# A change to a kernel

A Trainium2 kernel in raw Bass. Each change is traced through the code before it is run; then its result is given, and at the end why.

## The inputs

From the reference program:

~~~python
D_MODEL = 1024
BATCH = 1
SEQ = 256
DEPTH = 2
D_MIX = D_MODEL
DN_HEADS = 4
DN_HEAD_DIM = 128
DN_WIDTH = DN_HEADS * DN_HEAD_DIM
DN_CONV = 4
CHUNK = 64
SC_WIDTH = D_MIX - DN_WIDTH
SC_GROUPS = 4
SC_GROUP_DIM = SC_WIDTH // SC_GROUPS
SC_CONV = 3
D_FF = ((8 * D_MODEL + 3 * 256 - 1) // (3 * 256)) * 256
W_IN_COLS = 4 * DN_WIDTH + 2 * DN_HEADS + 3 * SC_WIDTH
EPS = 1e-6
SSM_WIDTH = 512
SSM_GROUP = 16
SSM_GROUPS = SSM_WIDTH // SSM_GROUP
SSM_STATE = 64
LOG_DT_MIN = math.log(1e-3)
LOG_DT_MAX = math.log(1e-1)
ATTN_HEADS = 8
HEAD_DIM = 64
ATTN_WIDTH = ATTN_HEADS * HEAD_DIM
Q_BLOCK = 128
D_FF_2 = 2816
FFN_RES = 0.5
N_SUB = 3
RMS_EPS = 1e-6
IN_WIDTH = SSM_WIDTH + 3 * ATTN_WIDTH + ATTN_HEADS + 2 * D_MODEL
_drawn_inputs = setup_inputs
def setup_inputs(seed=0):
    out = dict(first_inputs(seed))
    for name, value in second_inputs(seed + 1).items():
        if name != "x":
            out[name + "_2"] = value
    return out
def setup_inputs(seed=0):
    import zlib
    import numpy as np
    out = dict(_drawn_inputs(seed))
    spreads = {}
    factors = {'dn_norm_g': 4.811,
     'sc_norm_g': 3.056,
     'norm2_g': 2.866,
     'final_norm_g': 2.678,
     'mod_b_2': 2.916,
     'norm_pre_2': 4.31,
     'norm_post_2': 5.662,
     'ssm_a_re_2': 64.0,
     'ssm_a_im_2': 25.024,
     'ssm_log_dt_2': 200.0,
     'ssm_b_re_2': 34.872,
     'ssm_b_im_2': 34.504,
     'ssm_c_re_2': 200.0,
     'ssm_c_im_2': 200.0}
    for name, (base, spread) in spreads.items():
        noise = np.random.default_rng([zlib.crc32(name.encode()), seed]).standard_normal(out[name].shape)
        drawn = base * np.exp(spread * noise) if base else spread * noise
        out[name] = __import__('jax').numpy.asarray(drawn.astype(out[name].dtype))
    for name, factor in factors.items():
        out[name] = (out[name] * factor).astype(out[name].dtype)
    return out
~~~

## The kernel

This version passes the check below. Parts that the changes do not touch are left out, as marked.

~~~python
from contextlib import ExitStack
import numpy as np
import concourse.bass as bass
from concourse import mybir
F32 = mybir.dt.float32
F32R = mybir.dt.float32r
ALU = mybir.AluOpType
ACT = mybir.ActivationFunctionType
AX = mybir.AxisListType
P = 128
T = 256
TT = T // P
# ... lines 13 to 16 left out
HEADS, HD = 4, 128
# ... lines 18 to 21 left out
FT = 2816 // P
# ... lines 23 to 39 left out
        out.append(("down", j))
        out += [("gu", k) for k in (2 * j + 4, 2 * j + 5) if k < FT]
    return out
FIRST = (
# ... lines 44 to 50 stand in the diff
     ("nsum", 2), ("lvt", 6), ("nroot", 2), ("pair", 7), ("lvx", 6), ("nrow", 2), ("scan", 0),
     ("out", 0), ("nsum", 3), ("nroot", 3), ("out", 1), ("nrow", 3), ("out", 2), ("dsplit", 0)]
    + [("out", k) for k in range(3, DT - 1)] + [("acc", 1), ("norm", 1)]
    + ffn_order()[:10] + [("grow", 0)] + ffn_order()[10:] + [("acc", 0)]
# ... lines 55 to 71 left out
SECOND = (
    [("pre", 0)]
    + [s for k, step in enumerate(ffn_order()) for s in
# ... lines 75 to 114 left out
def numbered():
    n = dict(split=0, pair=0, stat=0, turn=0, bank=0, row=0, h=0, g=0, gt=0, gu=0, sq=0, x=0, y=0, mod=0)
    out = []
    for B, L, kind, i in STEPS:
# ... lines 119 to 126 left out
        n["h"] += {"norm": 8, "pre": 8, "aout": 2}.get(kind, 4 if (kind, i) in (("hout", 3), ("nrow", 3)) else 0)
# ... lines 128 to 136 left out
def columns(sizes):
    at, out = 0, {}
    for name, n in sizes:
        out[name] = (at, at + n)
        at += n
    return out, at
P1, N1 = columns([("norm1", 8), ("norm2", 8), ("conv", 12 * TAPS), ("sconv", 4 * STAPS), ("dn_g", 1), ("sc_g", 4),
# ... lines 144 to 150 stand in the diff
    with ExitStack() as ctx:
        def sb(name, shape, dt=F32):
            return ctx.enter_context(nc.sbuf_tensor(name, shape, dt))
        def ps(name, shape):
# ... lines 155 to 174 left out
        con = sb("con", [P, NC])
# ... lines 176 to 187 left out
        works = ps("works", [P, 4, 512])
        work = [works[:, i, :] for i in range(4)]
# ... lines 190 to 194 left out
        def c_(name, lo=0, hi=None):
            return view(con, PC, name, lo, hi)
        def p1_(L, name, lo=0, hi=None):
            return view(par1[:, L, :], P1, name, lo, hi)
        def p2_(L, name, lo=0, hi=None):
# ... lines 200 to 216 left out
        ident, triu, ones = c_("ident"), c_("triu"), c_("ones")
        triu_ones = con[:, PC["triu"][0]:PC["ones"][1]]
        def carve(whole, sizes, limit):
            cols, n = columns(sizes)
            assert n <= limit, (n, limit)
            return {k: whole[:, a:b] for k, (a, b) in cols.items()}
        A = carve(mx, [("q", 1024), ("k", 1024), ("v", 1024), ("rawp", 2 * 2 * 259), ("y", 1024), ("th", 1024),
                       ("z", 1024), ("scp", 4 * 258), ("sc", 1024), ("dec", 1024), ("lt", 1024), ("qk", 1024),
                       ("xt", 1024), ("x", 1024), ("lts", 1024), ("t", 1024), ("kd", 1024),
                       ("small", 204)], MXN)
# ... lines 227 to 238 stand in the diff
                                ("ea", 4), ("g", 8), ("gc", 16), ("eg", 8), ("ekd", 8), ("d", 8), ("bke", 8),
                                ("sp", 8), ("ngc", 8), ("rt", 32), ("rs", 32)], 204)
        def cols_of(a, b, part):
            return a.rearrange("p r (g e b) -> p r g e b", e=2, b=b)[:, :, :, part, :]
# ... lines 243 to 262 left out
        s2 = carve(Bx["small"], [("A", 24), ("B", 24)] + [(k, 16) for k in
# ... lines 264 to 269 left out
        (s_pe_stat, s_sq_done, s_hf_done, s_hhi_done, s_hlo_done, s_gate_th, s_hid_done,
         s_ghi_done, s_glo_done, s_x_done, s_y_scaled, s_mod_sb, s_c_th, s_csil_done, s_pe_crow, s_crow_done,
         s_glu_done, s_dve_self,
# ... lines 273 to 280 stand in the diff
         s_tab_sin, s_pe_bu, s_z_sum, s_z_in, s_wv_done, s_s_sum, s_pe_y, s_g_in, s_g_tanh,
         s_pe_f, s_f_dve, s_f_act, s_lf_done, s_pe_ck, s_cm_done, s_pe_vt, s_vt_sb, s_pe_sc,
         s_wide_sb, s_hfa_done, s_masks_done, s_cl_done, s_bu_half, s_part_zero, s_pe_part, s_part_sb, s_cum_zero, s_y_out, s_nm_done, s_p_exp, s_p_norm, s_pe_pt, s_pt_sb, s_pe_at, s_pads, s_dt_done) = (
            sem(n) for n in """pe_stat sq_done hf_done hhi_done hlo_done gate_th hid_done ghi_done glo_done
# ... lines 285 to 292 stand in the diff
            tab_sin pe_bu z_sum z_in wv_done s_sum pe_y g_in g_tanh
            pe_f f_dve f_act lf_done pe_ck cm_done pe_vt vt_sb pe_sc wide_sb hfa_done masks_done cl_done bu_half part_zero pe_part part_sb cum_zero y_out nm_done p_exp p_norm
            pe_pt pt_sb pe_at pads dt_done""".split())
# ... lines 296 to 303 left out
        for B, L, kind, i, n in NUMBERED:
# ... lines 305 to 314 left out
        chunk_of_unit = [c for c, (kind, _) in enumerate(chunks) if kind == "split" for _ in range(2)]
        chunk_of_mod = {n - 1: c for c, (kind, n) in enumerate(chunks) if kind == "mod"}
        mod_of_side = {k: m for m, k in SIDE_OF.items()}
        xs_of_mod, seen = {}, 0
        for B, L, kind, i, n in NUMBERED:
# ... lines 320 to 369 left out
        def _(pe):
            mm, tr = nc.tensor.matmul, nc.tensor.transpose
# ... lines 372 to 427 left out
            def heads(c):
                return [(h, c * HEADS + h, slice(h * P, (h + 1) * P)) for h in range(HEADS)]
            pe.wait_ge(con_in, 16)
            pe.wait_ge(p1_ld, 16)
            for B, L, kind, i, n in NUMBERED:
# ... lines 433 to 551 left out
                elif kind in ("gates", "flog"):
                    pe.wait_ge(s_hhi_done, n["h"])
                    dst = work[0] if kind == "gates" else turned
# ... lines 555 to 559 left out
                elif kind in ("gsum", "fsum"):
                    pe.wait_ge(s_part_sb, 4 * (2 * (B - 1) + L + 1))
                    dst = work[0] if kind == "gsum" else turned
# ... lines 563 to 565 left out
                elif kind == "decay":
                    pe.wait_ge(s_gates_done, L + 1)
                    mm(work[1][:, 0:8], triu, sm["g"], start=True, stop=True)
                    mm(work[1][:, 8:16], ones, sm["g"], start=True, stop=True).then_inc(s_pe_gc, 1)
# ... lines 570 to 574 left out
                elif kind == "nsum":
                    if i == 2:
                        pe.wait_ge(s_vb_done, 8 * (L + 1))
# ... lines 578 to 586 left out
                elif kind == "nrow":
# ... lines 588 to 590 left out
                    for j, dst in enumerate((work[2], work[3]) if i == 3 else (stat, turned)):
                        for e in range(2):
                            for c in range(TT):
                                k = 8 * i + 4 * j + 2 * e + c
                                last = mm(dst[:, e * T + c * P:e * T + c * P + P],
                                          sm["rs"][:, k:k + 1].to_broadcast([P, P]), ident, start=True, stop=True)
                        last.then_inc(s_pe_nrow, 1)
                elif kind == "kk":
                    pe.wait_ge(s_qk_ready, 4 * L + 2)
                    pe.wait_ge(s_gc_sb, L + 1)
                    for c in range(TT):
                        for h, r, cols in heads(c):
                            kc = kT[:, h, c * P:(c + 1) * P]
                            last = mm(work[c][:, cols], kc, kc, start=True, stop=True)
                        last.then_inc(s_pe_kk, 1)
                elif kind == "kq":
# ... lines 607 to 609 left out
                    for c in range(TT):
                        for h, r, cols in heads(c):
                            last = mm(work[2 + c][:, cols], kT[:, h, c * P:(c + 1) * P], qT[:, h, c * P:(c + 1) * P],
                                      start=True, stop=True)
                        last.then_inc(s_pe_kq, 1)
                elif kind in ("tokk", "tokv"):
                    if kind == "tokk":
                        pe.wait_ge(s_qk_ready, 4 * (L + 1))
                    else:
                        pe.wait_ge(s_silu_done, 6 * (L + 1))
                        pe.wait_ge(s_kd_done, 8 * (L + 1))
                    for c, dst in enumerate((stat, turned)):
# ... lines 622 to 677 stand in the diff
                                      start=True, stop=True)
                        last.then_inc(s_pe_t, 1)
# ... lines 680 to 692 stand in the diff
                    last.then_inc(s_pe_u0, 1)
                    pe.wait_ge(s_kd_done, 8 * (L + 1))
                    for h, r, cols in heads(1):
                        last = mm(work[1][:, cols], kd[:, r, :], xt[:, r, :], start=True, stop=True)
                    last.then_inc(s_pe_w, 1)
                    pe.wait_ge(s_vn0_done, L + 1)
                    for h, r, cols in heads(0):
                        last = mm(work[2][:, cols], kd[:, h, :], vn0[:, h, :], start=True, stop=True)
                    last.then_inc(s_pe_s, 1)
                    for h, r, cols in heads(1):
                        mm(work[3][:, cols], xt[:, r, :], vb[:, r, :], start=h == 0, stop=False, skip_group_check=True)
                    pe.wait_ge(s_w_done, L + 1)
                    pe.wait_ge(s_s_done, L + 1)
                    for h, r, cols in heads(1):
                        last = mm(work[3][:, cols], w_sb[:, h, :], s_sb[:, h, :], start=False, stop=True,
                                  skip_group_check=True)
                    last.then_inc(s_pe_u1, 1)
                    pe.wait_ge(s_qdec_done, L + 1)
                    for h in range(HEADS):
                        mm(work[h // 2][:, (h % 2) * T:(h % 2) * T + P], vn0[:, h, :], qk[:, h, :], start=h % 2 == 0,
                           stop=True, skip_group_check=True)
                    for h in range(HEADS):
# ... lines 715 to 717 left out
                    for h in range(HEADS):
# ... lines 719 to 807 left out
                elif kind == "turnp":
# ... lines 809 to 815 left out
                    tr(work[3][:, T:T + P], pr[:, i % 2, P:T], ident).then_inc(s_pe_pt, 1)
# ... lines 817 to 821 left out
        def _(act):
            f = nc.scalar.activation
            links = [0]
            def link(ins):
                links[0] += 1
                ins.then_inc(s_act_self, 1)
                act.wait_ge(s_act_self, links[0])
            fed = [0]
            def round_weights(limit):
                while fed[0] < min(limit, TOTAL["split"]):
# ... lines 832 to 836 left out
                    f(w_hi[:, v % SLOTS, :], raw[:, chunk_of_unit[v] % RAWS, (v % 2) * UNIT:(v % 2 + 1) * UNIT],
                      ACT.Copy).then_inc(s_hi_ready, 1)
# ... lines 839 to 855 left out
            def round_h(n, t, first=0):
                act.wait_ge(s_hf_done, n["h"] + t - first + 1)
                f(h_hi[:, t, :], hf[:, t, :], ACT.Copy).then_inc(s_hhi_done, 1)
            def round_g(g, slot):
                act.wait_ge(s_hid_done, g + 1)
                f(g_hi[:, slot, :], hid[:, g % 2, :], ACT.Copy).then_inc(s_ghi_done, 1)
# ... lines 862 to 868 left out
            f(csil[:, 0, :], c_("c"), ACT.Tanh, scale=0.5).then_inc(s_c_th, 1)
            f(ident_r[:], ident, ACT.Copy).then_inc(s_masks_done, 1)
            f(pen_r[:], c_("pen"), ACT.Copy).then_inc(s_masks_done, 1)
            act.wait_ge(x_ld, 16)
            act.wait_ge(p1_ld, 16)
            for B, L, kind, i, n in NUMBERED:
# ... lines 875 to 883 left out
                if kind in ("norm", "pre", "post", "final"):
# ... lines 885 to 896 left out
                    if kind in ("norm", "pre"):
                        into = turned_into(B, kind, i)
                        gain = p1_(L, f"norm{i + 1}") if B == 1 else s2["A"][:, 8 * i:8 * i + 8]
                        for made, split in ((0, None), (None, 0), (2, None), (None, 1), (None, 2), (4, None), (None, 3),
# ... lines 901 to 912 left out
                            else:
                                act.wait_ge(s_hfa_done, 4 * n["turn"] + split // 2 + 1)
                                f(h_hi[:, split, :], hf[:, split, :], ACT.Copy).then_inc(s_hhi_done, 1)
                elif kind == "grow":
                    for half, src in enumerate(row_banks(B, i, n)):
                        act.wait_ge(s_pe_row, 2 * n["row"] + half + 1)
                        f(grow[:, 512 * half:512 * half + 512], src[:], ACT.Copy).then_inc(s_row_done, 1)
                elif kind == "crow":
                    for half, src in enumerate((turned, work[3])):
                        act.wait_ge(s_pe_crow, half + 1)
                        f(crow[:, 512 * half:512 * half + 512], src[:], ACT.Copy).then_inc(s_crow_done, 1)
# ... lines 924 to 951 left out
                elif kind == "pair" and B == 1 and i < 6:
# ... lines 953 to 962 left out
                    f(rawp[:, i % 2, :, 3:3 + T], bank[:], ACT.Copy).then_inc(free, 1)
# ... lines 964 to 969 left out
                elif kind == "pair" and B == 1 and i < 12:
                    f(sc[:, i - 8, :], bank[:, 0, :], ACT.Copy).then_inc(s_c_done, 1)
                elif kind == "nsum":
                    src = [qT, kT, sc, None][i]
# ... lines 974 to 980 left out
                    squares(n["sq"], lambda j: work[j][:] if i == 3 else src[:, 2 * j:2 * j + 2, :], n_ready, count=2)
# ... lines 982 to 991 left out
                elif kind == "tokk":
                    for c, src in enumerate((stat, turned)):
                        act.wait_ge(s_pe_tokk, 2 * L + c + 1)
                        for h in range(HEADS):
                            r = c * HEADS + h
# ... lines 997 to 1016 stand in the diff
                    def round_sc(t):
                        act.wait_ge(s_scn_done, 4 * L + t + 1)
                        f(g_hi[:, t, :], hf[:, 4 + t, :], ACT.Copy).then_inc(s_sch_done, 1)
                    act.wait_ge(s_pe_u0, L + 1)
                    f(vn0, work[0][:], ACT.Copy).then_inc(s_vn0_done, 1)
                    act.wait_ge(s_pe_w, L + 1)
                    f(w_sb, work[1][:], ACT.Copy, scale=-1.0).then_inc(s_w_done, 1)
                    round_sc(0)
                    act.wait_ge(s_pe_s, L + 1)
                    f(s_sb, work[2][:], ACT.Copy).then_inc(s_s_done, 1)
                    round_sc(1)
                    act.wait_ge(s_pe_u1, L + 1)
                    f(vn1, work[3][:], ACT.Copy).then_inc(s_vn1_done, 1)
                    round_sc(2)
                    round_sc(3)
                elif kind == "dsplit":
                    act.wait_ge(s_unit_done, AT[1, L, "out", 0]["split"])
                    for t in range(4):
                        round_h(AT[1, L, "nrow", 3], t)
# ... lines 1036 to 1054 left out
                elif kind == "pair" and B == 2 and i < 8:
                    dst = (u2, q2, k2, v2)[i // 2]
                    f(dst[:, 2 * (i % 2):2 * (i % 2) + 2, :], bank[:], ACT.Copy,
                      scale=float(AD) ** -0.5 if i // 2 == 1 else 1.0).then_inc(free, 1)
                elif kind == "pair" and B == 2:
                    dst, t = (sga, i - 8) if i < 12 else (sgb, i - 12)
                    if i >= 12:
                        act.wait_ge(s_s_sum, 8 * L + 2 * ((i - 12) // 2 + 1))
                    f(dst[:, 2 * t:2 * t + 2, :], bank[:], ACT.Tanh, scale=0.5).then_inc(free, 1)
# ... lines 1064 to 1066 left out
                elif kind == "kzero":
                    act.wait_ge(s_pe_k0, L + 1)
                    act.wait_ge(s_k0_zero, L + 1)
                    for q in range(4):
                        rows = slice(32 * q, 32 * q + 32)
                        f(k0[rows, :, 32 * q:32 * q + 32], wide(n)[0][rows, 0:P].rearrange("p (u n) -> p u n", u=4),
                          ACT.Copy).then_inc(s_k0_sb, 1)
                elif kind == "bzero":
                    for e, src in enumerate(wide(n)):
                        act.wait_ge(s_pe_b0, 2 * L + e + 1)
                        f(b0[:, e, :], src[:], ACT.Copy).then_inc(s_b0_sb, 1)
# ... lines 1078 to 1093 left out
                elif kind == "vtok":
                    act.wait_ge(s_pe_vt, 2 * (L + 1))
                    for c, src in enumerate((turned, work[3])):
                        f(vt[:, c, :], src[:], ACT.Copy).then_inc(s_vt_sb, 1)
# ... lines 1098 to 1105 left out
                elif kind == "turnp":
# ... lines 1107 to 1109 left out
                    f(pt, work[3][:, 0:384], ACT.Copy).then_inc(s_pt_sb, 1)
# ... lines 1111 to 1121 left out
        def _(dve):
            v = nc.vector
            links = [0]
            def link(ins):
                links[0] += 1
                ins.then_inc(s_dve_self, 1)
                dve.wait_ge(s_dve_self, links[0])
            fed = [0]
            def low_weights(limit):
                while fed[0] < min(limit, TOTAL["split"]):
                    q = fed[0]
                    dve.wait_ge(s_hi_ready, q + 1)
                    v.tensor_tensor(w_lo[:, q % SLOTS, :],
                                    raw[:, chunk_of_unit[q] % RAWS, (q % 2) * UNIT:(q % 2 + 1) * UNIT],
                                    w_hi[:, q % SLOTS, :].bitcast(F32), ALU.subtract).then_inc(s_lo_ready, 1)
# ... lines 1137 to 1166 left out
            for B, L, kind, i, n in NUMBERED:
# ... lines 1168 to 1227 left out
                elif kind == "acc":
                    for q in range(2 * TT):
                        summed(dve, n, q)
                        src = after_out[q] if i == 1 else after_down[q]
                        v.tensor_tensor(chunk(x, q), chunk(x, q), src[:], ALU.add).then_inc(s_x_done, 1)
# ... lines 1233 to 1266 left out
                elif kind == "decay":
# ... lines 1268 to 1270 left out
                    v.tensor_tensor(sm["d"], sm["gc"][:, 8:16], sm["gc"][:, 0:8], ALU.subtract).then_inc(s_dd_done, 1)
# ... lines 1272 to 1274 left out
                elif kind == "pair" and B == 1 and i < 6:
# ... lines 1276 to 1278 left out
                    for k in range(TAPS - 1):
                        for e in range(2):
                            tile = 2 * i + e
                            y = yv[:, 2 * (i % 2) + e, :]
                            src = rawp[:, i % 2, e, k:k + T]
# ... lines 1284 to 1289 left out
                elif kind == "silu":
                    dve.wait_ge(s_th_done, 6 * L + i + 1)
                    dst = (qT, kT, vT)[i // 2]
# ... lines 1293 to 1300 left out
                elif kind == "pair" and B == 1 and i < 12:
# ... lines 1302 to 1306 left out
                    for k in range(STAPS):
                        tap = p1_(L, "sconv", t * STAPS + k, t * STAPS + k + 1)
                        src = scp[:, t, k:k + T]
# ... lines 1310 to 1326 left out
                elif kind == "nrow":
                    for j, rows in enumerate((work[2], work[3]) if i == 3 else (stat, turned)):
# ... lines 1329 to 1335 left out
                        else:
                            dst = (qT, kT, None, hf)[i][:, 2 * j:2 * j + 2, :]
                            ins = v.tensor_tensor(dst, dst, rows[:].rearrange("p (n t) -> p n t", t=T), ALU.mult)
# ... lines 1339 to 1342 left out
                elif kind == "kk":
                    for c in range(TT):
                        half, four = slice(512 * c, 512 * c + 512), slice(4 * c, 4 * c + 4)
# ... lines 1346 to 1359 stand in the diff
                        dve.wait_ge(s_pe_kq, 2 * L + c + 1)
                        half = slice(512 * c, 512 * c + 512)
                        v.tensor_tensor(A["qk"][:, half], A["dec"][:, half], work[2 + c][:], ALU.mult)\
                            .then_inc(s_qk_done, 1)
                elif kind == "tokv":
                    dve.wait_ge(s_pe_tokv, 2 * (L + 1))
                    for c, src in enumerate((stat, turned)):
                        for h in range(HEADS):
# ... lines 1368 to 1386 stand in the diff
                                            -1.0, None, ALU.mult).then_inc(s_x_upd, 1)
                        else:
                            v.tensor_scalar(xt[0:64, 4 * c:4 * c + 4, 64:P],
                                            works[0:64, 2 * c + 1, 0:T].rearrange("p (r b) -> p r b", b=64),
                                            -1.0, None, ALU.mult).then_inc(s_x_upd, 1)
                elif kind == "scan":
                    for t in range(4):
                        dve.wait_ge(s_sch_done, 4 * L + t + 1)
                        v.tensor_tensor(g_lo[:, t, :], hf[:, 4 + t, :], g_hi[:, t, :].bitcast(F32), ALU.subtract)\
                            .then_inc(s_scl_done, 1)
                elif kind == "dsplit":
                    for t in range(4):
                        low_h(AT[1, L, "nrow", 3], t)
# ... lines 1400 to 1415 left out
                        v.scalar_tensor_tensor(s2["A"][:, eight], modv[:, L, sub, 1, :], 1.0,
                                               p2_(L, "pre")[:, eight], ALU.add, ALU.mult)
# ... lines 1418 to 1433 left out
                elif kind == "coef" and i == 1:
# ... lines 1435 to 1437 left out
                    TTn(t["ph"], t["ph"], t["t1"], ALU.subtract).then_inc(s_co_dve, 1)
# ... lines 1439 to 1461 left out
                elif kind == "coef":
# ... lines 1463 to 1472 left out
                    elif i == 5:
                        TTn(cp[:, 0, 0], cp[:, 0, 0], t0, ALU.subtract)
                        STT(cp[:, 0, 1], cp[:, 0, 1], -1.0, t1, ALU.mult, ALU.subtract).then_inc(s_cre_done, 1)
# ... lines 1476 to 1496 left out
                elif kind == "table":
# ... lines 1498 to 1503 left out
                    else:
                        link(v.tensor_scalar(Bx["wv"], tabs[ut], ROUND, ROUND, ALU.add, ALU.subtract))
                        v.tensor_tensor(tabs[ut], tabs[ut], Bx["wv"], ALU.subtract).then_inc(s_tab_arg, 1)
                        dve.wait_ge(s_tab_arg, 4 * L + ut + 1)
                elif kind == "fwd":
# ... lines 1509 to 1512 left out
                    for dst, by, e in ((pa[:, 0, :], cosines[i], 0), (pb[:, 0, :], sines[i], 0),
                                       (pa[:, 1, :], sines[i], 1), (pb[:, 1, :], cosines[i], 1)):
                        v.tensor_tensor(tile(dst), tile(by), bu[:, e], ALU.mult).then_inc(s_z_in, 1)
# ... lines 1516 to 1518 left out
                    v.tensor_tensor(pb[:, 0, :], pb[:, 1, :], pb[:, 0, :], ALU.subtract).then_inc(s_z_sum, 1)
# ... lines 1520 to 1528 left out
                elif kind == "back":
# ... lines 1530 to 1539 left out
                    v.tensor_tensor(sst[:, 0, :], pa[:, 0, :], pa[:, 1, :], ALU.subtract).then_inc(s_s_sum, 1)
# ... lines 1541 to 1565 left out
                elif kind == "fsum":
                    dve.wait_ge(s_pe_f, L + 1)
                    v.tensor_tensor(s2["f"].rearrange("p (c n) -> p c n", c=2),
                                    turned[:, 0:16].rearrange("p (c n) -> p c n", c=2),
                                    p2_(L, "f_b").unsqueeze(1).to_broadcast([P, 2, 8]), ALU.add).then_inc(s_f_dve, 1)
# ... lines 1571 to 1573 left out
                elif kind == "cum":
                    dve.wait_ge(s_cm_done, 2 * (L + 1))
                    dve.wait_ge(s_cum_zero, L + 1)
                    for a, n_ in ((0, T), (T, P)):
                        v.scalar_tensor_tensor(cum_lo[0:8, a:a + n_], works[0:8, 2, 0:n_], -1.0,
                                               cum_hi[0:8, a:a + n_].bitcast(F32), ALU.mult, ALU.subtract).then_inc(s_cl_done, 1)
# ... lines 1580 to 1613 left out
        def _(pool):
            v = nc.gpsimd
            def low_g(g, slot):
                pool.wait_ge(s_ghi_done, g + 1)
                v.tensor_tensor(g_lo[:, slot, :], hid[:, g % 2, :], g_hi[:, slot, :].bitcast(F32), ALU.subtract)\
# ... lines 1619 to 1621 left out
            for B, L, kind, i, n in NUMBERED:
                if kind == "decay":
                    pool.wait_ge(s_gates_done, L + 1)
                    for c in range(TT):
                        pool.wait_ge(s_dec_done, 2 * L + c + 1)
                        for r in range(4 * c, 4 * c + 4):
                            v.tensor_scalar(lt[:, r, :], dec[:, r, :], sm["beta"][:, r:r + 1], None, ALU.mult)\
                                .then_inc(s_pool_db, 1)
                    pool.wait_ge(s_pool_db, 8 * (L + 1))
                    for c in range(TT):
                        four = dec[:, 4 * c:4 * c + 4, :]
                        v.tensor_tensor(four, four, triu.unsqueeze(1).to_broadcast([P, 4, P]), ALU.mult)\
                            .then_inc(s_decm_done, 1)
                elif kind == "kq":
                    pool.wait_ge(s_qk_ready, 4 * (L + 1))
# ... lines 1637 to 1651 stand in the diff
                    for t in range(2):
                        low_g(n["g"] + t, 2 * i + t)
def kernel(**inputs):
    import concourse.bacc as bacc
    from concourse.bass_utils import run_bass_kernel_spmd
    a = {k: np.asarray(v) for k, v in inputs.items()}
    f32 = np.float32
    def unit_of_columns(w_, c0):
        return w_[:, c0:c0 + P].reshape(DT, P, P).transpose(1, 0, 2).reshape(P, UNIT)
    def unit_of_two(w_, c0, c1):
        both = np.stack([w_[:, c0:c0 + P], w_[:, c1:c1 + P]])
# ... lines 1663 to 1665 left out
    for B, L, kind, i in STEPS:
        if kind == "pre":
            ffn = i // 2
        if B == 1:
            gate, up, down = a["ffn_w_gate"][L], a["ffn_w_up"][L], a["ffn_w_down"][L]
        else:
            both = a["ffn_w_in_2"][L, ffn]
            gate, up, down = both[:, :FT * P], both[:, FT * P:], a["ffn_w_out_2"][L, ffn]
        if kind == "mod":
            units += [a["mod_w_2"][B - 1][:, (2 * i + e) * P:(2 * i + e + 1) * P].T for e in range(2)]
        elif kind in ("lead", "pair") and B == 1:
            c0 = 4 * HEADS * HD + 2 * HEADS
            cols = [256 * i, 256 * i + P] if i < 8 else \
# ... lines 1679 to 1688 left out
        elif kind == "gu":
            units += [unit_of_columns(gate, i * P), unit_of_columns(up, i * P)]
# ... lines 1691 to 1697 left out
    w = np.stack(units).reshape(-1, 2, P, UNIT).transpose(0, 2, 1, 3).reshape(-1, P, 2 * UNIT)
    def tiles(vec):
        return vec.reshape(-1, P).T
    def rows(vec):
        return np.broadcast_to(vec.reshape(1, -1), (P, vec.size))
    def pack(cols, n, parts):
        out_ = np.zeros((P, n), f32)
        for name, (lo, hi) in cols.items():
            out_[:, lo:hi] = parts[name]
# ... lines 1707 to 1717 stand in the diff
    w_in = a["w_in"]
    lo = 4 * HEADS * HD
    p1 = np.stack([pack(P1, N1, {
        "norm1": tiles(a["norm1_g"][L]), "norm2": tiles(a["norm2_g"][L]),
# ... lines 1722 to 1726 left out
        "mod_b": tiles(a["mod_b_2"][L])}) for L in range(LAYERS)], axis=1)
    def ssm_b(b):
        out_ = np.zeros((P, 4, P), f32)
# ... lines 1730 to 1734 left out
    def ssm_c(c):
        out_ = np.zeros((P, ST, 32), f32)
# ... lines 1737 to 1740 left out
    p2 = np.stack([pack(P2, N2, {
# ... lines 1742 to 1760 left out
~~~

## The check

Each version is built for the chip and then run in the instruction-level simulator with its race detector on. The run must end, and the outputs must be finite and agree with the reference within bounds. A version can fail by a data race, a semaphore race, a deadlock, NaN or inf, wrong values, a read of memory that it has not written, or a refusal by the build. The simulator fills memory that was never written with NaN and refuses most reads of bytes that still belong to an earlier tile.

## Change 1, to the kernel above

~~~diff
--- before.py
+++ after.py
@@ -44,7 +44,7 @@
     [("norm", 0), ("pair", 0), ("crow", 0), ("lead", 1), ("silu", 0), ("pair", 1), ("gates", 0), ("lead", 6),
      ("silu", 1), ("pair", 6), ("gsum", 0), ("lead", 2), ("pair", 2), ("nsum", 0), ("decay", 0), ("lead", 3), ("silu", 2),
      ("pair", 3), ("lead", 8), ("silu", 3), ("pair", 8), ("lead", 9), ("nsum", 1), ("pair", 9), ("nroot", 1),
-     ("nrow", 1), ("lead", 4), ("kk", 0), ("nrow", 0), ("pair", 4), ("level", 0), ("kq", 0), ("lead", 5),
+     ("nrow", 1), ("lead", 4), ("kk", 0), ("nrow", 0), ("pair", 4), ("kq", 0), ("lead", 5),
      ("silu", 4), ("lvt", 1), ("tokk", 0), ("pair", 5), ("lvx", 1), ("lead", 10), ("silu", 5), ("lvt", 2),
      ("pair", 10), ("lvx", 2), ("lead", 11), ("lvt", 3), ("pair", 11), ("lvx", 3), ("lead", 12), ("lvt", 4),
      ("pair", 12), ("lvx", 4), ("lead", 13), ("lvt", 5), ("pair", 13), ("lvx", 5), ("tokv", 0), ("lead", 7),
@@ -144,7 +144,7 @@
                   ("w_ba", 8 * 8), ("dt_bias", 4), ("a_log", 4), ("mod_b", MODT)])
 P2, N2 = columns([("pre", 24), ("post", 24), ("w_f", 8 * 8), ("f_b", 8), ("a_re", ST), ("a_im", ST), ("log_dt", ST),
                   ("d", 4), ("b_re", 4 * P), ("b_im", 4 * P), ("c_re", ST * 32), ("c_im", ST * 32)])
-PC, NC = columns([("ident", P), ("triu", P), ("ones", P), ("m", 7 * P), ("pen", P), ("time", T // 2), ("c", 8),
+PC, NC = columns([("ident", P), ("triu", P), ("ones", P), ("m", 5 * 32), ("idc", 32), ("pen", P), ("time", T // 2), ("c", 8),
                   ("final", 8), ("sel", 8)])
 MXN = 17912
 def build(nc, w, x_in, const_in, p1_in, p2_in, bt_in, out):
@@ -227,12 +227,19 @@
         qT, kT, vT, yv, th, zs, sc = (A[k].rearrange("p (n t) -> p n t", t=T) for k in
                                       ("q", "k", "v", "y", "th", "z", "sc"))
         part = gate_t[:, 0, :]
-        dec, lt, qk, xt, xi, lts, tt, kd, vb = (A[k].rearrange("p (n t) -> p n t", t=P) for k in
-                                                ("dec", "lt", "qk", "xt", "x", "lts", "t", "kd", "v"))
+        dec, lt, qk, xt, lts, tt, kd, vb = (A[k].rearrange("p (n t) -> p n t", t=P) for k in
+                                                ("dec", "lt", "qk", "xt", "lts", "t", "kd", "v"))
         rawp = A["rawp"].rearrange("p (b i t) -> p b i t", b=2, i=2)
         scp = A["scp"].rearrange("p (n t) -> p n t", n=4)
         egr = hf[:, 0:2, :].rearrange("p n t -> p (n t)")
         qdec = hf[:, 2:4, :].rearrange("p n t -> p (n t)").rearrange("p (n t) -> p n t", t=P)
+        blocks = lambda a: a.rearrange("p (n t) -> p n t", t=32)
+        xi64 = A["x"][:, 0:512].rearrange("p (n t) -> p n t", t=64)
+        tt6 = A["t"][:, 0:512].rearrange("p (n t) -> p n t", t=64)
+        xi_c, xt_c = blocks(A["x"][:, 512:768]), blocks(A["x"][:, 768:1024])
+        tt_c, lt_c, tt5 = (blocks(A["t"][:, k:k + T]) for k in (0, 256, 512))
+        lts_c = [blocks(A["lts"][:, T * k:T * k + T]) for k in range(4)]
+        quarter = [slice(32 * p, 32 * p + 32) for p in range(4)]
         vn0, s_sb = lts[:, 0:4, :], lts[:, 4:8, :]
         w_sb, vn1 = tt[:, 0:4, :], tt[:, 4:8, :]
         sm = carve(A["small"], [("ba", 16), ("ap", 8), ("tb", 8), ("beta", 8), ("hb", 8), ("ab", 8), ("ln", 8),
@@ -273,8 +280,8 @@
          s_act_self, s_pe_ba, s_ba_ap, s_act_ap, s_gates_done, s_pe_gc, s_gc_sb, s_dd_done, s_act_eg,
          s_pe_grow, s_egr_done, s_dec_done, s_decm_done, s_pool_db,
          s_conv_done, s_th_done, s_silu_done, s_rt_done, s_rs_done, s_pe_nrow, s_qk_ready, s_pe_kk, s_lt_done,
-         s_pe_kq, s_qk_done, s_l0_masked, s_x0_done, s_pe_tokk, s_pe_tokv, s_kd_done, s_vb_done, s_pool_lts,
-         s_pe_x0, s_x0_sb, s_pe_t, s_t_sb, s_pe_dx,
+         s_pe_kq, s_qk_done, s_l0_masked, s_x0_done, s_ltc_done, s_xi_ready, s_zeroed, s_spread, s_pe_tokk, s_pe_tokv, s_kd_done, s_vb_done, s_pool_lts,
+         s_pe_t, s_t_sb, s_pe_dx,
          s_x_upd, s_z_th, s_c_done, s_pe_u0, s_vn0_done, s_pe_s, s_s_done, s_pe_w, s_w_done, s_pe_u1,
          s_vn1_done, s_qdec_done, s_pe_o, s_scn_done, s_sch_done, s_scl_done, s_ab_done, s_co_dve, s_co_act, s_cre_done, s_tab_arg,
          s_k0_zero, s_pe_k0, s_k0_sb, s_b0t_done, s_pe_b0, s_b0_sb,
@@ -285,8 +292,8 @@
             x_done y_scaled mod_sb c_th csil_done pe_crow crow_done glu_done dve_self act_self pe_ba ba_ap act_ap gates_done
             pe_gc gc_sb dd_done act_eg pe_grow egr_done dec_done decm_done pool_db
             conv_done th_done silu_done rt_done rs_done pe_nrow qk_ready pe_kk lt_done
-            pe_kq qk_done l0_masked x0_done pe_tokk pe_tokv kd_done vb_done pool_lts
-            pe_x0 x0_sb pe_t t_sb pe_dx
+            pe_kq qk_done l0_masked x0_done ltc_done xi_ready zeroed spread pe_tokk pe_tokv kd_done vb_done pool_lts
+            pe_t t_sb pe_dx
             x_upd z_th c_done pe_u0 vn0_done pe_s s_done pe_w w_done pe_u1
             vn1_done qdec_done pe_o scn_done sch_done scl_done ab_done co_dve
             co_act cre_done tab_arg k0_zero pe_k0 k0_sb b0t_done pe_b0 b0_sb
@@ -622,56 +629,52 @@
                         for h, r, cols in heads(c):
                             last = tr(dst[:, cols], (kT if kind == "tokk" else vT)[:, h, c * P:(c + 1) * P], ident)
                         last.then_inc(s_pe_tokk if kind == "tokk" else s_pe_tokv, 1)
-                elif kind == "level":
-                    for c in range(TT):
-                        pe.wait_ge(s_x0_done, 2 * L + c + 1)
-                        pe.wait_ge(s_lt_done, 2 * L + c + 1)
-                        for h, r, cols in heads(c):
-                            last = tr(work[c][:, cols], xi[:, r, :], ident)
-                        last.then_inc(s_pe_x0, 1)
                 elif kind == "lvt" and i < 5:
-                    for c in range(TT):
-                        pe.wait_ge(s_pool_lts, 8 * L + 2 * (i - 1) + c + 1)
-                        if i == 1:
-                            pe.wait_ge(s_x0_sb, 2 * (L + 1))
-                            pe.wait_ge(s_qk_done, 2 * (L + 1))
-                        else:
-                            pe.wait_ge(s_x_upd, 12 * L + 2 * (i - 2) + c + 1)
-                        for h, r, cols in heads(c):
-                            last = mm(work[2 * c][:, cols], lts[:, r, :], xt[:, r, :], start=True, stop=True)
-                        last.then_inc(s_pe_t, 1)
+                    pe.wait_ge(s_pool_lts, 4 * L + i)
+                    if i == 1:
+                        pe.wait_ge(s_x0_done, L + 1)
+                    else:
+                        pe.wait_ge(s_x_upd, 8 * L + i - 1)
+                    for r in range(8):
+                        for q in quarter:
+                            last = mm(work[0][q, 32 * r:32 * r + 32], lts_c[i - 1][q, r, :], xt_c[q, r, :],
+                                      start=True, stop=True)
+                    last.then_inc(s_pe_t, 1)
                 elif kind == "lvx" and i < 5:
-                    for c in range(TT):
-                        pe.wait_ge(s_t_sb, 12 * L + 2 * (i - 1) + c + 1)
-                        o = works[:, 2 * c + 1, :].rearrange("p (s r g b) -> p s r g b", s=2, r=HEADS, b=1 << i)
-                        for h, r, cols in heads(c):
-                            odd = tt[:, r, :].rearrange("p (g e b) -> p g e b", e=2, b=1 << i)[:, :, 1, :]
-                            even = xi[:, r, :].rearrange("p (g e b) -> p g e b", e=2, b=1 << i)[:, :, 0, :]
-                            mm(o[:, 0, h], xi[:, r, :], odd, start=True, stop=True)
-                            last = mm(o[:, 1, h], tt[:, r, :], even, start=True, stop=True)
-                        last.then_inc(s_pe_dx, 1)
+                    pe.wait_ge(s_t_sb, 8 * L + i)
+                    if i > 1:
+                        pe.wait_ge(s_xi_ready, 4 * L + i - 1)
+                    o = work[1][:, 0:P].rearrange("p (r g b) -> p r g b", r=8, b=1 << i)
+                    for r in range(8):
+                        for q in quarter:
+                            odd = tt_c[q, r, :].rearrange("p (g e b) -> p g e b", e=2, b=1 << i)[:, :, 1, :]
+                            last = mm(o[q, r], xi_c[q, r, :], odd, start=True, stop=True)
+                    last.then_inc(s_pe_dx, 1)
                 elif kind == "lvt" and i == 5:
-                    pe.wait_ge(s_x_upd, 12 * L + 8)
+                    pe.wait_ge(s_x_upd, 8 * L + 4)
+                    pe.wait_ge(s_qk_done, 2 * (L + 1))
                     for p in range(2):
                         up, low = slice(64 * p, 64 * p + 32), slice(64 * p + 32, 64 * p + 64)
                         for r in range(8):
-                            last = mm(works[up, 2 * p, 32 * r:32 * r + 32], lt[low, r, up], xt[low, r, low],
+                            last = mm(works[up, 2 * p, 32 * r:32 * r + 32], lt[low, r, up], xt_c[low, r, :],
                                       start=True, stop=True)
                         last.then_inc(s_pe_t, 1)
                 elif kind == "lvx" and i == 5:
+                    pe.wait_ge(s_xi_ready, 4 * (L + 1))
                     for p in range(2):
                         up, low = slice(64 * p, 64 * p + 32), slice(64 * p + 32, 64 * p + 64)
-                        pe.wait_ge(s_t_sb, 12 * L + 8 + p + 1)
+                        pe.wait_ge(s_t_sb, 8 * L + 4 + p + 1)
                         for r in range(8):
-                            last = mm(works[up, 2 * p + 1, 32 * r:32 * r + 32], xi[up, r, up], tt[up, r, 0:32],
+                            last = mm(works[up, 2 * p + 1, 32 * r:32 * r + 32], xi_c[up, r, :], tt5[up, r, :],
                                       start=True, stop=True)
                             if p == 0:
-                                last = mm(works[low, 1, T + 32 * r:T + 32 * r + 32], tt[up, r, 0:32], xi[up, r, up],
+                                last = mm(works[low, 1, T + 32 * r:T + 32 * r + 32], tt5[up, r, :], xi_c[up, r, :],
                                           start=True, stop=True)
                         last.then_inc(s_pe_dx, 1)
                 elif kind == "lvt":
                     up, low = slice(0, 64), slice(64, P)
-                    pe.wait_ge(s_x_upd, 12 * L + 10)
+                    pe.wait_ge(s_x_upd, 8 * L + 6)
+                    pe.wait_ge(s_spread, 6 * L + 4)
                     for c in range(TT):
                         for h, r, cols in heads(c):
                             last = mm(works[up, 2 * c, 64 * h:64 * h + 64], lt[low, r, up], xt[low, r, low],
@@ -680,13 +683,14 @@
                 elif kind == "lvx":
                     up = slice(0, 64)
                     for c in range(TT):
-                        pe.wait_ge(s_t_sb, 12 * L + 10 + c + 1)
+                        pe.wait_ge(s_t_sb, 8 * L + 6 + c + 1)
                         for h, r, cols in heads(c):
-                            last = mm(works[up, 2 * c + 1, 64 * h:64 * h + 64], xi[up, r, up], tt[up, r, 0:64],
+                            last = mm(works[up, 2 * c + 1, 64 * h:64 * h + 64], xi64[up, r, :], tt6[up, r, :],
                                       start=True, stop=True)
                         last.then_inc(s_pe_dx, 1)
                 elif kind == "scan":
-                    pe.wait_ge(s_x_upd, 12 * (L + 1))
+                    pe.wait_ge(s_x_upd, 8 * (L + 1))
+                    pe.wait_ge(s_spread, 6 * (L + 1))
                     pe.wait_ge(s_vb_done, 8 * (L + 1))
                     for h, r, cols in heads(0):
                         last = mm(work[0][:, cols], xt[:, h, :], vb[:, h, :], start=True, stop=True)
@@ -997,20 +1001,17 @@
                             by = sm["ekd"] if c == 0 else sm["bke"]
                             f(kd[:, r, :], src[:, h * P:(h + 1) * P], ACT.Copy, scale=by[:, r:r + 1])\
                                 .then_inc(s_kd_done, 1)
-                elif kind == "level":
-                    for c in range(TT):
-                        act.wait_ge(s_pe_x0, 2 * L + c + 1)
-                        f(xt[:, 4 * c:4 * c + 4, :], work[c][:], ACT.Copy).then_inc(s_x0_sb, 1)
+                elif kind == "lvt" and i < 5:
+                    act.wait_ge(s_pe_t, 8 * L + i)
+                    f(A["t"][:, 0:T], work[0][:, 0:T], ACT.Copy).then_inc(s_t_sb, 1)
                 elif kind == "lvt":
                     for c in range(TT):
-                        act.wait_ge(s_pe_t, 12 * L + 2 * (i - 1) + c + 1)
-                        if i < 5:
-                            dst, src = tt[:, 4 * c:4 * c + 4, :], work[2 * c][:]
-                        elif i == 5:
-                            dst = tt[64 * c:64 * c + 32, :, 0:32]
+                        act.wait_ge(s_pe_t, 8 * L + 2 * (i - 3) + c + 1)
+                        if i == 5:
+                            dst = tt5[64 * c:64 * c + 32, :, :]
                             src = works[64 * c:64 * c + 32, 2 * c, 0:T].rearrange("p (r b) -> p r b", b=32)
                         else:
-                            dst = tt[0:64, 4 * c:4 * c + 4, 0:64]
+                            dst = tt6[0:64, 4 * c:4 * c + 4, :]
                             src = works[0:64, 2 * c, 0:T].rearrange("p (r b) -> p r b", b=64)
                         f(dst, src, ACT.Copy).then_inc(s_t_sb, 1)
                 elif kind == "scan":
@@ -1346,14 +1347,16 @@
                         dve.wait_ge(s_pool_db, 8 * L + 4 * c + 4)
                         dve.wait_ge(s_pe_kk, 2 * L + c + 1)
                         v.tensor_tensor(A["lt"][:, half], A["lt"][:, half], work[c][:], ALU.mult).then_inc(s_lt_done, 1)
-                        dve.wait_ge(s_lt_done, 2 * L + c + 1)
-                        v.tensor_tensor(xi[:, four, :], lt[:, four, :],
-                                        c_("m", 0, P).unsqueeze(1).to_broadcast([P, 4, P]), ALU.mult)\
-                            .then_inc(s_l0_masked, 1)
-                        dve.wait_ge(s_l0_masked, 2 * L + c + 1)
-                        v.scalar_tensor_tensor(xi[:, four, :], xi[:, four, :], -1.0,
-                                               ident.unsqueeze(1).to_broadcast([P, 4, P]), ALU.mult, ALU.add)\
-                            .then_inc(s_x0_done, 1)
+                    dve.wait_ge(s_lt_done, 2 * (L + 1))
+                    for q in quarter:
+                        v.tensor_copy(lt_c[q], lt[q, :, q]).then_inc(s_ltc_done, 1)
+                    dve.wait_ge(s_ltc_done, 4 * (L + 1))
+                    v.tensor_tensor(xi_c, lt_c, c_("m", 0, 32).unsqueeze(1).to_broadcast([P, 8, 32]), ALU.mult)\
+                        .then_inc(s_l0_masked, 1)
+                    dve.wait_ge(s_l0_masked, L + 1)
+                    link(v.scalar_tensor_tensor(xi_c, xi_c, -1.0, c_("idc").unsqueeze(1).to_broadcast([P, 8, 32]),
+                                                ALU.mult, ALU.add))
+                    v.transpose(xt_c, xi_c).then_inc(s_x0_done, 1)
                 elif kind == "kq":
                     for c in range(TT):
                         dve.wait_ge(s_decm_done, 2 * L + c + 1)
@@ -1368,19 +1371,23 @@
                             r = c * HEADS + h
                             v.tensor_scalar(vb[:, r, :], src[:, h * P:(h + 1) * P], sm["hb"][:, r:r + 1], None,
                                             ALU.mult).then_inc(s_vb_done, 1)
+                elif kind == "lvx" and i < 5:
+                    dve.wait_ge(s_pe_dx, 8 * L + i)
+                    dve.wait_ge(s_x0_done, L + 1)
+                    odd = xt_c.rearrange("p r (g e b) -> p r g e b", e=2, b=1 << i)[:, :, :, 1, :]
+                    v.tensor_tensor(odd, odd, work[1][:, 0:P].rearrange("p (r g b) -> p r g b", r=8, b=1 << i),
+                                    ALU.subtract).then_inc(s_x_upd, 1)
+                    dve.wait_ge(s_x_upd, 8 * L + i)
+                    v.transpose(xi_c, xt_c).then_inc(s_xi_ready, 1)
                 elif kind == "lvx":
+                    if i == 5:
+                        dve.wait_ge(s_zeroed, 2 * (L + 1))
                     for c in range(TT):
-                        dve.wait_ge(s_pe_dx, 12 * L + 2 * (i - 1) + c + 1)
-                        if i < 5:
-                            four = slice(4 * c, 4 * c + 4)
-                            o = works[:, 2 * c + 1, :].rearrange("p (s r g b) -> p s r g b", s=2, r=HEADS, b=1 << i)
-                            odd, even = cols_of(xt[:, four, :], 1 << i, 1), cols_of(xi[:, four, :], 1 << i, 0)
-                            v.tensor_tensor(odd, odd, o[:, 0], ALU.subtract)
-                            v.tensor_tensor(even, even, o[:, 1], ALU.subtract).then_inc(s_x_upd, 1)
-                        elif i == 5:
+                        dve.wait_ge(s_pe_dx, 8 * L + 2 * (i - 3) + c + 1)
+                        if i == 5:
                             up, low = slice(64 * c, 64 * c + 32), slice(64 * c + 32, 64 * c + 64)
                             if c == 0:
-                                v.tensor_scalar(xi[low, :, up], works[low, 1, T:2 * T].rearrange("p (r b) -> p r b", b=32),
+                                v.tensor_scalar(xi64[low, :, up], works[low, 1, T:2 * T].rearrange("p (r b) -> p r b", b=32),
                                                 -1.0, None, ALU.mult)
                             v.tensor_scalar(xt[up, :, low],
                                             works[up, 2 * c + 1, 0:T].rearrange("p (r b) -> p r b", b=32),
@@ -1637,15 +1644,24 @@
                     pool.wait_ge(s_egr_done, L + 1)
                     v.tensor_tensor(qdec, qT[:, :, P:T], egr.rearrange("p (n t) -> p n t", t=P), ALU.mult)\
                         .then_inc(s_qdec_done, 1)
-                elif kind in ("kk", "lvt") and i < 4:
-                    lev = i + 1
-                    for c in range(TT):
-                        pool.wait_ge(s_lt_done, 2 * L + c + 1)
-                        if lev > 1:
-                            pool.wait_ge(s_pe_t, 12 * L + 2 * (lev - 2) + c + 1)
-                        v.tensor_tensor(lts[:, 4 * c:4 * c + 4, :], lt[:, 4 * c:4 * c + 4, :],
-                                        c_("m", lev * P, (lev + 1) * P).unsqueeze(1).to_broadcast([P, 4, P]), ALU.mult)\
+                elif kind == "kk":
+                    pool.wait_ge(s_ltc_done, 4 * (L + 1))
+                    for lev in range(1, 5):
+                        v.tensor_tensor(lts_c[lev - 1], lt_c,
+                                        c_("m", 32 * lev, 32 * lev + 32).unsqueeze(1).to_broadcast([P, 8, 32]), ALU.mult)\
                             .then_inc(s_pool_lts, 1)
+                    v.memset(A["xt"], 0.0).then_inc(s_zeroed, 1)
+                    v.memset(A["x"][:, 0:512], 0.0).then_inc(s_zeroed, 1)
+                elif kind == "lvt" and i == 5:
+                    pool.wait_ge(s_zeroed, 2 * (L + 1))
+                    pool.wait_ge(s_x_upd, 8 * L + 4)
+                    pool.wait_ge(s_xi_ready, 4 * (L + 1))
+                    pool.wait_ge(s_qdec_done, L + 1)
+                    for k, (dst, src) in enumerate([(xt[q, :, q], xt_c[q]) for q in quarter[2:]]
+                                                   + [(xi64[q, :, q], xi_c[q]) for q in quarter[:2]]
+                                                   + [(xt[q, :, q], xt_c[q]) for q in quarter[:2]]):
+                        v.tensor_copy(dst, src).then_inc(s_spread, 1)
+                        pool.wait_ge(s_spread, 6 * L + k + 1)
                 elif kind == "gu":
                     low_g(n["g"], i % 4)
                 elif kind == "gelu":
@@ -1707,11 +1723,12 @@
         return out_
     idx = np.arange(P)
     same = lambda size: (idx[:, None] // size) == (idx[None, :] // size)
-    masks = [same(2 * z) & ~same(z) & (idx[:, None] > idx[None, :]) for z in (1, 2, 4, 8, 16, 32, 64)]
+    masks = [same(2 * z) & ~same(z) & (idx[:, None] > idx[None, :]) for z in (1, 2, 4, 8, 16)]
     future = np.where(idx[None, :] > idx[:, None], BIG, 0.0)
     const = pack(PC, NC, {
         "ident": np.eye(P), "triu": (idx[:, None] <= idx[None, :]), "ones": np.ones((P, P)),
-        "m": np.concatenate(masks, axis=1), "pen": -future,
+        "m": np.concatenate([np.tile(m[:32, :32], (4, 1)) for m in masks], axis=1),
+        "idc": np.tile(np.eye(32), (4, 1)), "pen": -future,
         "time": np.broadcast_to(np.arange(BLK)[None, :], (P, BLK)), "c": tiles(a["c_2"][0]),
         "final": tiles(a["final_norm_g"]),
         "sel": ((idx[:, None] % 32) == np.arange(8)[None, :])})
~~~

### Trace

1. Hunks in order.
- Step list: `("level", 0)` is removed, so `kq` now follows `("pair", 4)`.
- Constants: `m` shrinks from 7*P to 5*32 columns and `idc` (32) is new.
- Views: `xi` goes. `xi64` is x[0:512], `xi_c` x[512:768], `xt_c` x[768:1024]. In "t", `tt_c` is 0:256, `lt_c` 256:512, `tt5` 512:768, and `tt6` 0:512. `lts_c` is four 256-column slices of "lts".
- Semaphores: `ltc_done`, `xi_ready`, `zeroed` and `spread` arrive; `pe_x0` and `x0_sb` go.
- PE: `lvt`/`lvx` below 5 become 32x32 matmuls in banks 0 and 1. Levels 5 and 6 use the new views, and counts go from 12L to 8L.
- ACT: the `level` copy is gone, and one copy per small level remains.
- DVE: `kk` packs diagonals and transposes; `lvx` subtracts and transposes.
- Pool: masks, two memsets, six spread copies.
- Host: five tiled masks and `idc`.

2. Names and constants. The target tuple has `s_l0_masked, s_x0_done, s_ltc_done, s_xi_ready, s_zeroed, s_spread`; the string has `l0_masked x0_done ltc_done xi_ready zeroed spread`. They match, and so does `pe_t t_sb pe_dx`. Masks are five of [128, 32], 160 columns, equal to 5*32; `idc` is [128, 32]. `triu` and `ones` remain adjacent. The semaphore set grows by two; the full count is not printed.

3. Counts for a layer. `s_pe_t`: four single increments, two at level 5, two at level 6, so 8. ACT waits at level 5 for `8 * L + 2 * (i - 3) + c + 1`, which is 8L+5 and 8L+6; at level 6, 8L+7 and 8L+8. `s_t_sb`, `s_pe_dx` and `s_x_upd` also total 8 each. `s_xi_ready` totals 4, `s_spread` 6, `s_zeroed` 2, `s_ltc_done` 4, `s_pool_lts` 4, `s_x0_done` 1. Every printed wait fits these totals.

4. Arithmetic. `xi_c` starts as X = I - L0 per block, and `xt_c` is its transpose. `lvt` gives `lts.T @ xt`, the transpose of X·Ls. `lvx` gives X^T times the odd columns of that, the odd columns of (X·Ls·X)^T, and DVE subtracts them from the odd part of `xt_c`. For i=1, b=2 and g=8; for i=4, b=16 and g=1. Both give 16 columns per r, so `work[1][:, 0:P]` with r=8 is 128 columns. The even columns of X^T need no correction, because Ls only has odd rows. The refreshed `xi_c` is the transpose, so the old even update has a replacement.

5. Does the Vector transpose keep blocks in place? The Trainium skill's Vector page describes 32x32 blocks transposed independently, which is what eight blocks in each 32-partition group need. Whether the builder accepts a [128, 8, 32] pattern is not stated there; this remains a small uncertainty.

6. Small-level hazards. PE `lvt` 1 waits `s_pool_lts >= 4L+1` and `s_x0_done >= L+1`; the latter follows DVE's reads of banks 0 and 1 in `kk`, so the removed `level` waits are covered. ACT copies bank 0 to `tt_c` after `s_pe_t`. PE `lvx` 1 waits `s_t_sb`. DVE waits `s_pe_dx`, subtracts, waits `s_x_upd`, then transposes into `xi_c`, whose PE readers have finished. `lvt` 2 waits `s_x_upd >= 8L+1`, which implies ACT left bank 0. `lvx` 2 waits `s_xi_ready >= 4L+1`, so neither `xi_c` nor bank 1 is touched early. Level 4 repeats this with 8L+3 and 4L+3.

7. Do four row tiles writing one bank collide? `work[0][q, ...]` uses row group p and column group p, so each writes its own quadrant. The PSUM page quotes AWS that different row tiles must not access one bank at once, while its measured collision is for one bank × quadrant, and it calls each partition's bank a separate RAM. Each matmul is a whole group, and `start=True` clears only the bits of its own quadrant. The quoted AWS warning leaves some doubt, but no pair here shares a bank × quadrant.

8. Level 5. PE waits `s_x_upd >= 8L+4` and `s_qk_done >= 2(L+1)`, so banks 2 and 3 are free of `kq`. It reads `lt[low, r, up]` and `xt_c[low]`, writing at `up`. `lvx` 5 waits all four `s_xi_ready`, writes banks 1 and 3, and for p=0 also quadrant 1 of bank 1. DVE waits `s_zeroed >= 2(L+1)` before writing `xi64[low, :, up]` and `xt[up, :, low]`. Pool's diagonal copies touch other columns, so the concurrent writes are disjoint.

9. Level 6 initialization. `xt[low, r, low]` with rows 64:128 needs quarters 2 and 3, the off-diagonal, and zeros. Spread copies 1 and 2 are exactly these quarters, copies 3 and 4 fill `xi64`, and PE waits `s_spread >= 6 * L + 4`. Pool waits after each copy, so that prefix is well defined. Zeros precede via `s_zeroed`. Quarters 0 and 1 of `xt` come last, and `scan` waits 6(L+1). No element of `xt` is unwritten.

10. Aliases. `tt6` covers `tt_c` and `lt_c`. The last `lt_c` reader is Pool's fourth mask, waited by PE at `lvt` 4, before ACT writes `tt6`. The last `tt_c` reader is PE `lvx` 4, earlier in PE order than the `s_pe_t` ACT waits on. `tt5` starts at 512, beyond `tt6`. `vn0`, `s_sb`, `w_sb` and `vn1` are written in `scan` after PE reads. In layer 1, DVE's `lt_c` write waits `s_pe_kk`, which follows layer 0's scan matmuls; matmuls complete in program order. Pool's memsets follow through `s_ltc_done`.

11. Did `kq` lose protection with `level` gone? Its own waits, lines 607 to 609, are left out. It needs `qT`, whose final DVE update in `nrow` 0 comes after DVE's `kk`. Printed lines show no lost ordering for banks 2 and 3.

12. Deadlock? Pool `kk` waits DVE `ltc_done`; DVE's `s_pool_db` comes from Pool's earlier `decay`. Pool at `lvt` 5 needs `x_upd` 8L+4, produced without Pool beyond its masks and its earlier `decay`. PE then waits for spread at `lvt` 6. No cycle appears.

13. Operand legality: new starts are 0, 32, 64 and 96; Pool touches only SBUF; the subtract takes one PSUM input. The broadcast mask inputs start in quadrant 0.

14. Weighing: no fault follows from the printed lines. The riskiest new access is PE's read of the assembled `xt`, closed by `pe.wait_ge(s_spread, 6 * L + 4)` with the `s_x_upd` wait. What remains is the builder's view of the 3-D transpose and hidden aliases. A pass is forecast.

Verdict before the run: it passes the check (chance of passing: 78 in 100).

### Result

The version passed the check. It also gave the right result on a Trainium2 chip.

## Why change 1 passed

A near version failed with a data race:

~~~text
RaceCondition: Serialization hazard (Pool instruction with Q7 core 4 reading SBUF partitions 64-79 then Pool instruction with Q7 core 0 reading SBUF partitions 64-79): the earlier instruction is Pool instruction #22 and engine Pool is only synchronized with Pool instructions through #21 when the current instruction issues; two Q7 cores both reading, or both writing, the same 16 SBUF partitions at the same time can corrupt data and hang the Pool engine (seen on trn2 hardware). Make the Pool engine wait for the earlier instruction's completion before it issues the current one.
Earlier instruction:
[cut]
~~~

From that version to this one:

~~~diff
--- before.py
+++ after.py
@@ -1657,4 +1657,5 @@
                     pool.wait_ge(s_x_upd, 8 * L + 4)
                     pool.wait_ge(s_xi_ready, 4 * (L + 1))
+                    pool.wait_ge(s_qdec_done, L + 1)
                     for k, (dst, src) in enumerate([(xt[q, :, q], xt_c[q]) for q in quarter[2:]]
                                                    + [(xi64[q, :, q], xi_c[q]) for q in quarter[:2]]
~~~

The easiest place to break is Pool's spread at `lvt` 5. The first copy is `xt[q, :, q]` from `xt_c[q]` with q from `quarter[2:]`, so it starts at partition 64. Q7 cores are counted from an operand's start partition, so core 0 reads 64-79. The Pool instruction before it in step order is the `qdec` `tensor_tensor` in `kq`. It covers all 128 partitions from start 0, so there core 4 reads 64-79.

`pool.wait_ge(s_qdec_done, L + 1)` makes Pool wait for `qdec` before that copy. The near version lacks only this line, and its message names core 4 and then core 0 on 64-79. The message names cores, not operations, but the pair is `qdec` and the first copy: the added wait is on `qdec` alone, and of the six copies only the first has core 0 on 64-79. "Synchronized through #21" fits the `s_zeroed` wait, which covers the second memset just before `qdec`.

The deciding rule comes from the message: two Q7 cores must not read, or write, the same 16 partitions at once. The GPSIMD page adds that consecutive Pool instructions are no barrier between cores. Among the six copies, whose starts change, no two cores meet on the same 16 partitions, since each copy covers only its own quarter; `pool.wait_ge(s_spread, 6 * L + k + 1)` after each copy is not needed between them for this rule.

The trace in hindsight. The forecast was right, but the decisive risk was not examined. Step 9 came nearest: "Pool waits after each copy" looks at waits between Pool instructions, yet for data order only. Step 12 leaves out the `s_qdec_done` wait, and step 13 lists starts 0, 32, 64 and 96 without asking which Q7 core serves which partitions. Step 14 therefore names another access as the riskiest. The counts of 8, 4, 6 and 2 hold when recounted. Step 11 rests partly on left-out lines 607 to 609. The result settles the doubts about the 3-D transpose in step 5 and, for this pattern, about four row tiles in one bank in step 7; the chip run was right too.

To carry over. When a change adds Pool instructions that start at a different partition from the Pool instruction before them, map Q7 cores from each operand's start and look for a completion wait on that earlier instruction, even if the two share no data.
